# A change to a kernel

A Trainium2 kernel in Tile for eight cores. Each change is traced through the code before it is run; then its result is given, and at the end why.

## The inputs

From the reference program:

~~~python
D_MODEL = 1024
BATCH = 1
SEQ = 1024
DEPTH = 1
MIX_WIDTH = D_MODEL
ATTN_WIDTH = MIX_WIDTH // 2
POOL_WIDTH = MIX_WIDTH - ATTN_WIDTH
HEAD_DIM = 64
N_HEADS = ATTN_WIDTH // HEAD_DIM
POOL_WINDOWS = (2, 4, 8, 16)
N_POOL_GROUPS = len(POOL_WINDOWS)
POOL_GROUP = POOL_WIDTH // N_POOL_GROUPS
D_FF = 4 * D_MODEL
PLE_DIM = 256
Q_BLOCK = 128
LN_EPS = 1e-5
RMS_EPS = 1e-6
DN_ALPHA = float((2 * DEPTH) ** 0.25)
DN_BETA = float((8 * DEPTH) ** -0.25)
PROJ_WIDTH = 3 * ATTN_WIDTH + POOL_WIDTH
kernel_name = "hymba_stickbreak_pool_deepnorm"
_first_inputs = setup_float32
_narrow_inputs = setup_float32
~~~

The reference program's inputs, by name, type and shape, before any split over the cores:

~~~text
x: bfloat16 [1, 1024, 1024]
p: bfloat16 [1, 1, 1024, 256]
emb_ln_g: bfloat16 [1024]
emb_ln_b: bfloat16 [1024]
w_in: bfloat16 [1, 1024, 2048]
attn_out_g: bfloat16 [1, 512]
w_pool: bfloat16 [1, 4, 128, 128]
pool_scale: bfloat16 [1, 512]
w_out: bfloat16 [1, 1024, 1024]
ln1_g: bfloat16 [1, 1024]
ln1_b: bfloat16 [1, 1024]
w_up: bfloat16 [1, 1024, 4096]
w_down: bfloat16 [1, 4096, 1024]
ln2_g: bfloat16 [1, 1024]
ln2_b: bfloat16 [1, 1024]
w_ple: bfloat16 [1, 256, 1024]
w_ple_gate: bfloat16 [1, 1024, 1024]
ln3_g: bfloat16 [1, 1024]
ln3_b: bfloat16 [1, 1024]
~~~

## The kernel

This version passes the check below.

~~~python
import concourse.bass as bass
from concourse import mybir
BF = mybir.dt.bfloat16
F32 = mybir.dt.float32
AF = mybir.ActivationFunctionType
OP = mybir.AluOpType
ALPHA = float(2 ** 0.25)
LN_EPS = 1e-5
RMS_EPS = 1e-6
CORES = [list(range(8))]
ROW = ("core_a", "core_b", "hbm")
def input_shard_spec():
    return {"p": (None, None, ROW, None)}
def kernel(tc, ins, outs):
    nc = tc.nc
    out = outs[0]
    pid = nc.partition_id()
    x = ins["x"][0]
    w_in = ins["w_in"][0]
    w_out = ins["w_out"][0]
    w_up = ins["w_up"][0]
    w_down = ins["w_down"][0]
    w_gate = ins["w_ple_gate"][0]
    w_ple = ins["w_ple"][0]
    cp = tc.alloc_tile_pool(name="const", bufs=1)
    wp = tc.alloc_tile_pool(name="weights", bufs=1)
    sp = tc.alloc_tile_pool(name="work", bufs=1)
    ap = tc.alloc_tile_pool(name="attn", bufs=1)
    nsm = [4]
    pp = tc.alloc_tile_pool(name="psum", bufs=1, space=bass.MemoryType.PSUM)
    def big():
        return pp.tile([128, 1024], F32, name="big", tag="big", bufs=1)
    def tps():
        return pp.tile([128, 8, 128], BF, name="tps", tag="tps", bufs=2)
    def small():
        return pp.tile([128, 512], F32, name="sm", tag="sm", bufs=nsm[0])
    def halves():
        return [pp.tile([128, 512], F32, name="half", tag="half", bufs=4) for _ in range(2)]
    ET = mybir.EngineType
    ms = tc.manual_schedule(engines={ET.PE, ET.Activation, ET.DVE, ET.Pool, ET.SP})
    ms.__enter__()
    warm = cp.tile([128, 512], BF, name="warm")
    nc.vector.memset(warm[:], 0.0)
    dum = cp.tile([128, 1], F32, name="dum")
    nc.scalar.activation(dum[:], warm[:, 0:1], AF.Sigmoid)
    cnt = ap.tile([128, 128], F32, name="cnt", tag="b", bufs=3)
    nc.gpsimd.iota(cnt[:], pattern=[[1, 128]], base=1, channel_multiplier=0, allow_small_or_imprecise_dtypes=True)
    ball = ap.tile([128, 4, 3, 128], BF, name="ball")
    band = ap.tile([128, 3, 128], BF, name="band")
    inv = ap.tile([128, 128], F32, name="inv", tag="b", bufs=3)
    nc.vector.reciprocal(out=inv[:], in_=cnt[:])
    for g, w in enumerate((2, 4, 8, 16)):
        nc.vector.tensor_scalar(out=ball[:, g, 2], in0=inv[:], scalar1=1.0 / w, scalar2=None, op0=OP.max)
    ident = cp.tile([128, 128], BF, name="ident")
    nc.gpsimd.memset(ident[:], 0.0)
    nc.gpsimd.affine_select(out=ident[:], in_=ident[:], pattern=[[-1, 128]], compare_op=OP.not_equal,
                            fill=1.0, base=0, channel_multiplier=1)
    neghalf = cp.tile([128, 8], F32, name="neghalf")
    nc.gpsimd.memset(neghalf[:], -0.5)
    def rsqrt(dst, var, eps):
        nc.gpsimd.tensor_scalar(out=dst, in0=var, scalar1=eps, scalar2=None, op0=OP.add)
        return nc.gpsimd.tensor_tensor(out=dst, in0=dst, in1=neghalf[:, 0:dst.shape[1]], op=OP.pow)
    def rstd_of(mv):
        rstd = sp.tile([128, 1], F32, name="rstd", bufs=2)
        nc.vector.tensor_scalar(out=rstd[:], in0=mv[:, 1:2], scalar1=LN_EPS, scalar2=None, op0=OP.add)
        i = nc.gpsimd.tensor_tensor(out=rstd[:], in0=rstd[:], in1=neghalf[:, 0:1], op=OP.pow)
        return rstd, i
    xin = [ap.tile([128, 1024], BF, name="xin", bufs=8) for _ in range(8)]
    xr = x.rearrange("(t p) d -> p t d", p=128)
    wq = ap.tile([128, 8, 4, 64], BF, name="wq", tag="b", bufs=3)
    w_in_r = w_in.rearrange("(k p) (s h c) -> p k s h c", p=128, s=4, h=8)
    VEC = [("emb_ln_g", 8), ("emb_ln_b", 8), ("ln1_g", 8), ("ln1_b", 8), ("ln2_g", 8), ("ln2_b", 8),
           ("attn_out_g", 4), ("pool_scale", 4)]
    vrows = [ap.tile([16, 128], BF, name="vrows0"), ap.tile([40, 128], BF, name="vrows1")]
    def vload(eng, i):
        name, n = VEC[i]
        r0 = sum(m for _, m in VEC[(0 if i < 2 else 2):i])
        src = ins[name][:] if name.startswith("emb") else ins[name][0]
        eng.dma_start(out=vrows[i >= 2][r0:r0 + n, :], in_=src.rearrange("(k p) -> k p", p=128))
    def wqload(eng, sec):
        eng.dma_start(out=wq[:, :, sec, :],
                      in_=w_in_r[:, :, sec, bass.ds(pid, 1), :].rearrange("p k h c -> p k (h c)"))
    BC = ["emb_ln_g", "emb_ln_b", "ln1_g", "ln1_b", "ln2_g", "ln2_b", "ln3_g", "ln3_b"]
    brow = cp.tile([8, 1024], BF, name="brow")
    def rowload(eng, i):
        src = ins[BC[i]][:] if i < 2 else ins[BC[i]][0]
        eng.dma_start(out=brow[i:i + 1, :], in_=src.unsqueeze(0))
    vload(nc.scalar, 0)
    vload(nc.scalar, 1)
    nc.sync.dma_start(out=xin[0][:], in_=xr[:, 0])
    xown = sp.tile([128, 1024], BF, name="xown")
    nc.sync.dma_start(out=xown[:], in_=x[bass.ds(pid * 128, 128), :])
    wqload(nc.sync, 0)
    wqload(nc.scalar, 2)
    wqload(nc.sync, 1)
    wqload(nc.scalar, 3)
    for t in range(1, 4):
        nc.sync.dma_start(out=xin[t][:], in_=xr[:, t])
    def stats(src):
        st = sp.tile([128, 2, 6], F32, name="st", bufs=2)
        for h in range(2):
            nc.vector.bn_stats(out=st[:, h], in_=src[:, h * 512:(h + 1) * 512])
        mv = sp.tile([128, 2], F32, name="mv", bufs=2)
        nc.vector.bn_aggr(out=mv[:], in_=st[:])
        rstd, i = rstd_of(mv)
        return mv, rstd, i
    def dep(a, b, why):
        tc.add_manual_dep(a.ins, b.ins.name,
                          mybir.DependencyInfo(mybir.DependencyClass.Sync, mybir.DependencyReason.DATA), reason=why)
    mv0, rstd0, stat_i = stats(xown)
    rstds = ap.tile([128, 8, 1], F32, name="rstds")
    with tc.collective(replica_groups=CORES, shared_outs=[rstds[:]], sems=1) as cc:
        (r,) = cc.sems
        n = cc.remote_dma_broadcast_einops(rstds[:], rstd0[:], remote_sem=r, repeat="R p f -> S p R f")
        cc.wait_inc(r, n, acquire=[rstds[:]])
    for t in range(4, 8):
        i = nc.sync.dma_start(out=xin[t][:], in_=xr[:, t])
        if t == 4:
            dep(i, stat_i, "the statistics travel first")
    for i in range(8):
        rowload(nc.sync, i)
    for i in range(2, 8):
        vload(nc.sync, i)
    wpl = cp.tile([64, 8, 128], BF, name="wpl")
    nc.sync.dma_start(out=wpl[:], in_=ins["w_pool"][0].rearrange("g (h c) d -> c (g h) d", h=2))
    pown = sp.tile([128, 256], BF, name="pown")
    nc.sync.dma_start(out=pown[:], in_=ins["p"][0, 0])
    wo = wp.tile([128, 8, 1024], BF, name="wo", tag="wo")
    wu = wp.tile([128, 8, 4096], BF, name="wu", tag="wu")
    wl = wp.tile([128, 2, 1024], BF, name="wl")
    chain = []
    def wload(dst, src):
        i = nc.sync.dma_start(out=dst, in_=src)
        if len(chain) >= 3:
            dep(i, chain[-3], "limit weight loads in flight")
        chain.append(i)
        return i
    sel = cp.tile([8, 8, 128], BF, name="sel")
    bc = {}
    def bcast(i, scale):
        bc[BC[i]] = (ap if i < 2 else cp).tile([128, 1024], BF, name="bc_" + BC[i])
        for h in range(2):
            hs = slice(h * 512, (h + 1) * 512)
            ps = small()
            nc.tensor.matmul(ps[:], lhsT=sel[:, i], rhs=brow[:, hs], start=True, stop=True)
            nc.scalar.activation(bc[BC[i]][:, hs], ps[:], AF.Copy, scale=scale)
    w_out_r = w_out.rearrange("(k p) n -> p k n", p=128)
    for k in (4, 6, 0, 2):
        wload(wo[:, k:k + 2], w_out_r[:, k:k + 2])
    wload(wl[:], w_ple.rearrange("(k p) n -> p k n", p=128))
    w_up_r = w_up.rearrange("(k p) n -> p k n", p=128)
    def upload(j):
        return wload(wu[:, :, j * 256:(j + 1) * 256], w_up_r[:, :, j * 256:(j + 1) * 256])
    for j in range(6):
        upload(j)
    mask = cp.tile([128, 128], BF, name="mask")
    qkT = ap.tile([128, 1024], BF, name="qkT")
    kT0 = ap.tile([128, 1024], BF, name="kT0")
    def build_bands():
        for g, w in enumerate((2, 4, 8, 16)):
            nc.gpsimd.memset(ball[:, g, 0:2], 1.0 / w)
        for g, w in enumerate((2, 4, 8, 16)):
            for m in (0, 2):
                nc.gpsimd.affine_select(out=ball[:, g, m], in_=ball[:, g, m], pattern=[[1, 128]],
                                        compare_op=OP.is_ge, fill=0.0, base=0, channel_multiplier=-1)
                nc.gpsimd.affine_select(out=ball[:, g, m], in_=ball[:, g, m], pattern=[[-1, 128]],
                                        compare_op=OP.is_ge, fill=0.0, base=w - 1, channel_multiplier=1)
            nc.gpsimd.affine_select(out=ball[:, g, 1], in_=ball[:, g, 1], pattern=[[-1, 128]], compare_op=OP.is_ge,
                                    fill=0.0, base=w - 1 - 128, channel_multiplier=1)
        nc.gpsimd.memset(mask[:], 0.0)
        nc.gpsimd.affine_select(out=mask[:], in_=mask[:], pattern=[[-1, 128]], compare_op=OP.is_gt,
                                fill=-1e30, base=0, channel_multiplier=1)
        nc.gpsimd.tensor_copy(out=band[:], in_=ball[:, bass.ds(pid // 2, 1)].rearrange("p o m t -> p (o m) t"))
        for m in (0, 2):
            nc.gpsimd.tensor_tensor(out=band[:, m], in0=band[:, m], in1=ident[:], op=OP.subtract)
    qkvu = ap.tile([128, 8, 256], BF, name="qkvu")
    send_d = ap.tile([64, 8, 128], BF, name="send_d")
    send_o = ap.tile([128, 8, 64], BF, name="send_o")
    oraw = ap.tile([128, 8, 64], F32, name="oraw")
    ss = ap.tile([128, 8], F32, name="ss")
    rr = ap.tile([128, 8], F32, name="rr")
    foldb = ap.tile([128, 256], F32, name="foldb")
    wqc = ap.tile([128, 8, 256], BF, name="wqc")
    xTs, ws, wTs = {}, {}, {}
    col = {}
    def vectors(part, names):
        m = sum(n for _, n in names)
        vps = tps()
        nc.tensor.transpose(vps[:, 0, 0:m], vrows[part][:], ident[0:m, 0:m])
        vf = cp.tile([128, m], F32, name="vT%d" % part)
        nc.vector.tensor_copy(out=vf[:], in_=vps[:, 0, 0:m])
        o = 0
        for name, n in names:
            col[name] = vf[:, o:o + n]
            o += n
    def warmup(n):
        wps = big()
        for i in range(n):
            nc.tensor.matmul(wps[:, 0:512], lhsT=warm[:, 0:128], rhs=warm[:], start=True, stop=True)
    def keep_warm(n):
        wps = small()
        for i in range(n):
            nc.tensor.matmul(wps[:], lhsT=warm[:, 0:128], rhs=warm[:], start=True, stop=True)
    def fold_in():
        gb = ap.tile([128, 2, 8, 128], BF, name="gb", tag="E", bufs=3)
        nc.scalar.copy(out=gb[:, 0], in_=col["emb_ln_g"].unsqueeze(2).to_broadcast([128, 8, 128]))
        nc.vector.tensor_copy(out=gb[:, 1], in_=col["emb_ln_b"].unsqueeze(2).to_broadcast([128, 8, 128]))
        build_bands()
        fold = small()
        wqf = wq[:].rearrange("p k s c -> p k (s c)")
        for k in range(8):
            nc.tensor.matmul(fold[:, 0:256], lhsT=gb[:, 0, k], rhs=wqf[:, k], start=(k == 0), stop=(k == 7))
        foldm = ap.tile([128, 256], BF, name="foldm")
        nc.scalar.activation(foldm[:], fold[:, 0:256], AF.Copy, scale=1.0 / 1024)
        fold2 = small()
        for k in range(8):
            nc.tensor.matmul(fold2[:, 0:256], lhsT=gb[:, 1, k], rhs=wqf[:, k], start=(k == 0), stop=(k == 7))
        for k in range(8):
            nc.vector.tensor_scalar(out=wqc[:, k], in0=wqf[:, k], scalar1=col["emb_ln_g"][:, k:k + 1], scalar2=None,
                                    op0=OP.mult)
        for k in (0, 4):
            nc.vector.tensor_tensor(out=wqc[:, k:k + 4], in0=wqc[:, k:k + 4],
                                    in1=foldm[:].unsqueeze(1).to_broadcast([128, 4, 256]), op=OP.subtract)
        nc.scalar.copy(out=foldb[:], in_=fold2[:, 0:256])
    def load_x(t):
        tp = tps()
        for k in range(8):
            nc.tensor.transpose(tp[:, k], xin[t][:, k * 128:(k + 1) * 128], ident[:])
        xTs[t] = ap.tile([128, 8, 128], BF, name="xTa", bufs=3)
        nc.scalar.copy(out=xTs[t][:], in_=tp[:])
    pqs = {}
    def project(t):
        pqs[t] = small()
        for k in range(8):
            nc.tensor.matmul(pqs[t][:, 0:256], lhsT=xTs[t][:, k], rhs=wqc[:, k], start=(k == 0), stop=(k == 7))
    def project_out(t):
        nc.vector.scalar_tensor_tensor(out=qkvu[:, t], in0=pqs[t][:, 0:256], scalar=rstds[:, t], in1=foldb[:],
                                       op0=OP.mult, op1=OP.add)
    def qk(t):
        tq = tps()
        nc.tensor.transpose(tq[:, 0], qkvu[:, t, 0:128], ident[:])
        nc.tensor.transpose(tq[:, 1], qkvu[:, t, 64:192], ident[:])
        cs = slice(t * 128, (t + 1) * 128)
        nc.vector.tensor_copy(out=qkT[:, cs], in_=tq[:, 0])
        nc.vector.tensor_copy(out=kT0[0:64, cs], in_=tq[0:64, 1])
    def pooldiff(t0):
        pd = small()
        for t in range(t0, t0 + 4):
            dst = pd[0:64, (t - t0) * 128:(t - t0 + 1) * 128]
            nc.tensor.matmul(dst, lhsT=qkvu[:, t, 192:256], rhs=band[:, 2 if t == 0 else 0], start=True,
                             stop=(t == 0))
            if t > 0:
                nc.tensor.matmul(dst, lhsT=qkvu[:, t - 1, 192:256], rhs=band[:, 1], start=False, stop=True)
        nc.scalar.copy(out=send_d[:, t0:t0 + 4].rearrange("p a b -> p (a b)"), in_=pd[0:64, :])
    def cuts(t, np):
        N = 128 * (t + 1)
        np = np or (1 if N <= 512 else 2)
        c = [N * i // np // 128 * 128 for i in range(np)] + [N]
        return N, [(c[i], c[i + 1]) for i in reversed(range(np))]
    bs = {}
    def scores(t, np=None):
        N, parts = cuts(t, np)
        z = big()
        for c0 in reversed(range(0, N, 512)):
            c1 = min(N, c0 + 512)
            nc.tensor.matmul(z[:, c0:c1], lhsT=qkT[:, t * 128:(t + 1) * 128], rhs=kT0[:, c0:c1], start=True,
                             stop=(c1 != N))
            if c1 == N:
                nc.tensor.matmul(z[:, N - 128:N], lhsT=ident[:], rhs=mask[:], start=False, stop=True)
        b = ap.tile([128, 1024], F32, name="b", bufs=3)
        for lo, hi in parts:
            nc.scalar.activation(b[:, lo:hi], z[:, lo:hi], AF.Sigmoid, scale=-0.125)
        bs[t] = b
    def weigh(t, np=None):
        N, parts = cuts(t, np)
        b = bs[t]
        E = ap.tile([128, 1025], F32, name="E", tag="E", bufs=3)
        w = ap.tile([128, 1024], BF, name="w", tag="w", bufs=4)
        nc.gpsimd.memset(E[:, N:N + 1], 1.0)
        for lo, hi in parts:
            rb = b[:, lo:hi][:, ::-1]
            nc.vector.tensor_tensor_scan(E[:, lo:hi][:, ::-1], rb, rb, 1.0 if hi == N else E[:, hi:hi + 1],
                                         OP.mult, OP.bypass)
            eng = nc.vector if np == 4 and lo == 0 else nc.gpsimd
            eng.tensor_tensor(out=w[:, lo:hi], in0=E[:, lo + 1:hi + 1], in1=E[:, lo:hi], op=OP.subtract)
        ws[t] = w
    def wtrans(t, np=1):
        w = ws[t]
        wT = ap.tile([128, 8, 128], BF, name="wT", bufs=3)
        n = (t + 1) // np
        for i in reversed(range(np)):
            if np > 1:
                keep_warm(2)
            tw = tps()
            for kb in reversed(range(i * n, (i + 1) * n)):
                nc.tensor.transpose(tw[:, kb], w[:, kb * 128:(kb + 1) * 128], ident[:])
            if np > 1 and i % 2 == 0:
                nc.vector.tensor_copy(out=wT[:, i * n:(i + 1) * n], in_=tw[:, i * n:(i + 1) * n])
            else:
                nc.scalar.copy(out=wT[:, i * n:(i + 1) * n], in_=tw[:, i * n:(i + 1) * n])
        wTs[t] = wT
    def attend(t):
        po = small()
        for kb in reversed(range(t + 1)):
            nc.tensor.matmul(po[:, 0:64], lhsT=wTs[t][:, kb], rhs=qkvu[:, kb, 128:192], start=(kb == t),
                             stop=(kb == 0))
        sq = ap.tile([128, 64], BF, name="sq", bufs=2)
        nc.scalar.activation(sq[:], po[:, 0:64], AF.Square, scale=0.125, accum_out=ss[:, t:t + 1])
        nc.scalar.copy(out=oraw[:, t], in_=po[:, 0:64])
    rcv_d = sp.tile([64, 8, 128], BF, name="rcv_d")
    rcv_o = sp.tile([128, 8, 64], BF, name="rcv_o")
    nx = sp.tile([128, 1024], BF, name="nx")
    res = sp.tile([128, 1024], BF, name="res")
    def norm(dst, src, mv, rstd):
        nc.vector.tensor_scalar(out=dst, in0=src, scalar1=mv[:, 0:1], scalar2=rstd[:], op0=OP.subtract, op1=OP.mult)
    def affine(dst, nrm, g, b):
        nc.gpsimd.tensor_tensor(out=dst, in0=nrm, in1=bc[g][:], op=OP.mult)
        nc.gpsimd.tensor_tensor(out=dst, in0=dst, in1=bc[b][:], op=OP.add)
    nc.scalar.copy(out=sel[:], in_=ident[0:8, 0:8].unsqueeze(2).to_broadcast([8, 8, 128]))
    warmup(7)
    load_x(0)
    vectors(0, VEC[:2])
    warmup(6)
    load_x(1)
    nc.gpsimd.memset(kT0[64:128, :].bitcast(F32), 0.0)
    fold_in()
    for i in range(12):
        if i >= 7:
            keep_warm(3)
        if i < 8:
            project(i)
        if 0 <= i - 1 < 8:
            qk(i - 1)
        if i < 8:
            project_out(i)
        if i + 2 < 8:
            load_x(i + 2)
        if 0 <= i - 4 < 7:
            wtrans(i - 4)
        if 0 <= i - 5 < 7:
            attend(i - 5)
        if 0 <= i - 1 < 8:
            scores(i - 1, 4 if i == 8 else None)
        if i == 9:
            cx = tc.collective(replica_groups=CORES, shared_outs=[rcv_d[:], rcv_o[:]], sems=2)
            cc = cx.__enter__()
            rd, ro = cc.sems
            nd = cc.remote_dma_broadcast_einops(rcv_d[:], send_d[:], remote_sem=rd, rearrange="R p S f -> S p R f")
            rsqrt(rr[:, 0:4], ss[:, 0:4], RMS_EPS)
        if 0 <= i - 2 < 8:
            weigh(i - 2, 4 if i == 9 else None)
        if i in (5, 8):
            pooldiff((i - 5) // 3 * 4)
        if i == 2:
            norm(nx[:], xown[:], mv0, rstd0)
        if i == 8:
            vectors(1, VEC[2:])
    wtrans(7, 4)
    rsqrt(rr[:, 4:7], ss[:, 4:7], RMS_EPS)
    attend(7)
    rsqrt(rr[:, 7:8], ss[:, 7:8], RMS_EPS)
    nc.vector.tensor_tensor(out=send_o[:, 0:7], in0=oraw[:, 0:7],
                            in1=rr[:, 0:7].unsqueeze(2).to_broadcast([128, 7, 64]), op=OP.mult)
    last_o = nc.vector.tensor_scalar(out=send_o[:, 7], in0=oraw[:, 7], scalar1=rr[:, 7:8], scalar2=None,
                                     op0=OP.mult)
    no = cc.remote_dma_broadcast_einops(rcv_o[:], send_o[:], remote_sem=ro, rearrange="R p S f -> S p R f")
    bcast(0, ALPHA)
    bcast(1, ALPHA)
    nc.vector.tensor_tensor(out=res[:], in0=nx[:], in1=bc["emb_ln_g"][:], op=OP.mult)
    nc.vector.tensor_tensor(out=res[:], in0=res[:], in1=bc["emb_ln_b"][:], op=OP.add)
    cc.wait_inc(rd, nd, acquire=[rcv_d[:]])
    cc.wait_inc(ro, no, acquire=[rcv_o[:]])
    cx.__exit__(None, None, None)
    dep(upload(6), last_o, "the heads travel first")
    for j in range(7, 16):
        upload(j)
    ap.release()
    pp.release()
    nsm[0] = 2
    pp = tc.alloc_tile_pool(name="psum2", bufs=1, space=bass.MemoryType.PSUM, reuse_waits="tile")
    dp = tc.alloc_tile_pool(name="wdown", bufs=1, reuse_waits="tile")
    wd = dp.tile([128, 32, 1024], BF, name="wd")
    wg = wp.tile([128, 8, 1024], BF, name="wg", tag="wo")
    w_down_r = w_down.rearrange("(k p) n -> p k n", p=128)
    for j in range(16):
        wload(wd[:, 2 * j:2 * j + 2], w_down_r[:, 2 * j:2 * j + 2])
    w_gate_r = w_gate.rearrange("(k p) n -> p k n", p=128)
    for k in range(0, 8, 2):
        wload(wg[:, k:k + 2], w_gate_r[:, k:k + 2])
    def add_res(ps):
        for h in range(2):
            hs = slice(h * 512, (h + 1) * 512)
            nc.tensor.matmul(ps[h][:], lhsT=ident[:], rhs=res[:, hs], start=True, stop=False)
    def ln(ps, g, b):
        st = sp.tile([128, 2, 6], F32, name="st", bufs=2)
        for h in range(2):
            nc.vector.bn_stats(out=st[:, h], in_=ps[h][:])
        mv = sp.tile([128, 2], F32, name="mv", bufs=2)
        nc.vector.bn_aggr(out=mv[:], in_=st[:])
        rstd, _ = rstd_of(mv)
        nmr = sp.tile([128, 1], F32, name="nmr", bufs=2)
        nc.vector.scalar_tensor_tensor(out=nmr[:], in0=mv[:, 0:1], scalar=-1.0, in1=rstd[:], op0=OP.mult,
                                       op1=OP.mult)
        nrm = [dp.tile([128, 512], BF, name="nrm", tag="nrm", bufs=2) for _ in range(2)]
        norm(nrm[0][:], ps[0][:], mv, rstd)
        nc.scalar.activation(nrm[1][:], ps[1][:], AF.Identity, bias=nmr[:], scale=rstd[:])
        xT = [dp.tile([128, 4, 128], BF, name="xT", tag="xT", bufs=2) for _ in range(2)]
        for h in range(2):
            tn = tps()
            for k in range(4):
                nc.tensor.transpose(tn[:, k], nrm[h][:, k * 128:(k + 1) * 128], ident[:])
            for k in range(4):
                c = h * 4 + k
                if h:
                    nc.scalar.activation(xT[h][:, k], tn[:, k], AF.Identity, bias=col[b][:, c:c + 1],
                                         scale=col[g][:, c:c + 1])
                else:
                    nc.vector.tensor_scalar(out=xT[h][:, k], in0=tn[:, k], scalar1=col[g][:, c:c + 1],
                                            scalar2=col[b][:, c:c + 1], op0=OP.mult, op1=OP.add)
        return nrm, [xT[k // 4][:, k % 4] for k in range(8)]
    def new_res(nrm, g, b):
        for h in range(2):
            hs = slice(h * 512, (h + 1) * 512)
            nc.gpsimd.tensor_tensor(out=res[:, hs], in0=nrm[h][:], in1=bc[g][:, hs], op=OP.mult)
            nc.gpsimd.tensor_tensor(out=res[:, hs], in0=res[:, hs], in1=bc[b][:, hs], op=OP.add)
    yT = sp.tile([128, 4, 128], BF, name="yT")
    py = small()
    for g in range(4):
        for h in range(2):
            nc.tensor.matmul(py[:, g * 128:(g + 1) * 128], lhsT=wpl[:, 2 * g + h], rhs=rcv_d[:, 2 * g + h],
                             start=(h == 0), stop=(h == 1))
    for g in range(4):
        nc.vector.tensor_scalar(out=yT[:, g], in0=py[:, g * 128:(g + 1) * 128],
                                scalar1=col["pool_scale"][:, g:g + 1], scalar2=None, op0=OP.mult)
    tpp = tps()
    for k in range(2):
        nc.tensor.transpose(tpp[:, k], pown[:, k * 128:(k + 1) * 128], ident[:])
    pT = sp.tile([128, 2, 128], BF, name="pT")
    nc.vector.tensor_copy(out=pT[:], in_=tpp[:, 0:2])
    pl = halves()
    for h in range(2):
        for k in range(2):
            nc.tensor.matmul(pl[h][:], lhsT=pT[:, k], rhs=wl[:, k, h * 512:(h + 1) * 512],
                             start=(k == 0), stop=(k == 1))
    ple = sp.tile([128, 1024], BF, name="ple")
    for h in range(2):
        nc.scalar.copy(out=ple[:, h * 512:(h + 1) * 512], in_=pl[h][:])
    pm = halves()
    add_res(pm)
    for h in range(2):
        for g in range(4):
            nc.tensor.matmul(pm[h][:], lhsT=yT[:, g], rhs=wo[:, 4 + g, h * 512:(h + 1) * 512],
                             start=False, stop=False)
    keep_warm(4)
    to = tps()
    rof = rcv_o[:].rearrange("p r f -> p (r f)")
    for k in range(4):
        nc.tensor.transpose(to[:, k], rof[:, k * 128:(k + 1) * 128], ident[:])
    oT = sp.tile([128, 4, 128], BF, name="oT")
    for k in range(4):
        nc.vector.tensor_scalar(out=oT[:, k], in0=to[:, k], scalar1=col["attn_out_g"][:, k:k + 1],
                                scalar2=None, op0=OP.mult)
    for h in range(2):
        for k in range(4):
            nc.tensor.matmul(pm[h][:], lhsT=oT[:, k], rhs=wo[:, k, h * 512:(h + 1) * 512],
                             start=False, stop=(k == 3))
    keep_warm(10)
    n1, x1T = ln(pm, "ln1_g", "ln1_b")
    hT = dp.tile([128, 32, 128], BF, name="hT")
    for j in range(4):
        ph = halves()
        for f in range(8):
            ff = j * 8 + f
            for k in range(8):
                nc.tensor.matmul(ph[f // 4][:, f % 4 * 128:(f % 4 + 1) * 128], lhsT=wu[:, k, ff * 128:(ff + 1) * 128], rhs=x1T[k],
                                 start=(k == 0), stop=(k == 7))
        for h in range(2):
            rl = dp.tile([128, 512], BF, name="rl", bufs=2)
            nc.scalar.activation(rl[:], ph[h][:], AF.Relu)
            dst = hT[:, j * 8 + h * 4:j * 8 + h * 4 + 4].rearrange("p a b -> p (a b)")
            nc.vector.tensor_tensor(out=dst, in0=rl[:], in1=rl[:], op=OP.mult)
        bcast(2 + j, ALPHA)
        if j == 1:
            new_res(n1, "ln1_g", "ln1_b")
    pdn = halves()
    for h, k in [(h, k) for k in range(28) for h in range(2)] + [(h, k) for h in range(2) for k in range(28, 32)]:
        nc.tensor.matmul(pdn[h][:], lhsT=hT[:, k], rhs=wd[:, k, h * 512:(h + 1) * 512], start=(k == 0),
                         stop=(k == 31))
        if k == 27:
            nc.tensor.matmul(pdn[h][:], lhsT=ident[:], rhs=res[:, h * 512:(h + 1) * 512], start=False, stop=False)
            bcast(6 + h, 1.0)
    keep_warm(10)
    n2, x2T = ln(pdn, "ln2_g", "ln2_b")
    new_res(n2, "ln2_g", "ln2_b")
    pg = halves()
    r3 = dp.tile([128, 1024], F32, name="r")
    for h in range(2):
        hs = slice(h * 512, (h + 1) * 512)
        for k in range(8):
            nc.tensor.matmul(pg[h][:], lhsT=x2T[k], rhs=wg[:, k, hs], start=(k == 0), stop=(k == 7))
        sg = dp.tile([128, 512], BF, name="sg", tag="rl", bufs=2)
        nc.scalar.activation(sg[:], pg[h][:], AF.Sigmoid)
        sgm = dp.tile([128, 512], BF, name="sgm", bufs=2)
        nc.vector.tensor_tensor(out=sgm[:], in0=sg[:], in1=ple[:, hs], op=OP.mult)
        nc.vector.tensor_tensor(out=r3[:, hs], in0=res[:, hs], in1=sgm[:], op=OP.add)
    mv, rstd, _ = stats(r3)
    n3 = dp.tile([128, 1024], BF, name="n3")
    norm(n3[:], r3[:], mv, rstd)
    y = sp.tile([128, 1024], BF, name="nx")
    nc.vector.tensor_tensor(out=y[:], in0=n3[:], in1=bc["ln3_g"][:], op=OP.mult)
    nc.vector.tensor_tensor(out=y[:], in0=y[:], in1=bc["ln3_b"][:], op=OP.add)
    ms.__exit__(None, None, None)
    every = wp.tile([128, 8, 1024], BF, name="every", tag="wu")
    with tc.collective(replica_groups=CORES, shared_outs=[every[:]], sems=1) as cc:
        (r,) = cc.sems
        n = cc.remote_dma_broadcast_einops(every[:], y[:], remote_sem=r, repeat="R p f -> S p R f")
        cc.wait_inc(r, n, acquire=[every[:]])
    nc.sync.dma_start(out=out[0].rearrange("(r p) f -> p r f", p=128), in_=every[:])
    for pool in (pp, dp, sp, wp, cp):
        pool.release()
~~~

## The check

Each version is built for the chip and then run in the instruction-level simulator with its race detector on. The run must end, and the outputs must be finite and agree with the reference within bounds. A version can fail by a data race, a semaphore race, a deadlock, NaN or inf, wrong values, a read of memory that it has not written, or a refusal by the build. The simulator fills memory that was never written with NaN and refuses most reads of bytes that still belong to an earlier tile. Tile gives a tile its slot at its first write; tiles of one tag take their slots in the order in which the code first writes them, while other ready work may be reordered; a deadlock over slots is found when the kernel is built.

## Change 1, to the kernel above

~~~diff
--- before.py
+++ after.py
@@ -1,5 +1,7 @@
 import concourse.bass as bass
 from concourse import mybir
+from concourse.libnrt import PhysicalAddress, logical_to_physical_core_id
+from concourse.replica_groups import get_dma_mask_from_physical
 BF = mybir.dt.bfloat16
 F32 = mybir.dt.float32
 AF = mybir.ActivationFunctionType
@@ -69,24 +71,16 @@
     xr = x.rearrange("(t p) d -> p t d", p=128)
     wq = ap.tile([128, 8, 4, 64], BF, name="wq", tag="b", bufs=3)
     w_in_r = w_in.rearrange("(k p) (s h c) -> p k s h c", p=128, s=4, h=8)
-    VEC = [("emb_ln_g", 8), ("emb_ln_b", 8), ("ln1_g", 8), ("ln1_b", 8), ("ln2_g", 8), ("ln2_b", 8),
-           ("attn_out_g", 4), ("pool_scale", 4)]
-    vrows = [ap.tile([16, 128], BF, name="vrows0"), ap.tile([40, 128], BF, name="vrows1")]
-    def vload(eng, i):
-        name, n = VEC[i]
-        r0 = sum(m for _, m in VEC[(0 if i < 2 else 2):i])
-        src = ins[name][:] if name.startswith("emb") else ins[name][0]
-        eng.dma_start(out=vrows[i >= 2][r0:r0 + n, :], in_=src.rearrange("(k p) -> k p", p=128))
+    BC = ["emb_ln_g", "emb_ln_b", "ln1_g", "ln1_b", "ln2_g", "ln2_b", "ln3_g", "ln3_b"]
+    brow = cp.tile([9, 1024], BF, name="brow")
+    def rowload(eng, i):
+        src = ins[BC[i]][:] if i < 2 else ins[BC[i]][0]
+        eng.dma_start(out=brow[i:i + 1, :], in_=src.unsqueeze(0))
     def wqload(eng, sec):
         eng.dma_start(out=wq[:, :, sec, :],
                       in_=w_in_r[:, :, sec, bass.ds(pid, 1), :].rearrange("p k h c -> p k (h c)"))
-    BC = ["emb_ln_g", "emb_ln_b", "ln1_g", "ln1_b", "ln2_g", "ln2_b", "ln3_g", "ln3_b"]
-    brow = cp.tile([8, 1024], BF, name="brow")
-    def rowload(eng, i):
-        src = ins[BC[i]][:] if i < 2 else ins[BC[i]][0]
-        eng.dma_start(out=brow[i:i + 1, :], in_=src.unsqueeze(0))
-    vload(nc.scalar, 0)
-    vload(nc.scalar, 1)
+    rowload(nc.scalar, 0)
+    rowload(nc.scalar, 1)
     nc.sync.dma_start(out=xin[0][:], in_=xr[:, 0])
     xown = sp.tile([128, 1024], BF, name="xown")
     nc.sync.dma_start(out=xown[:], in_=x[bass.ds(pid * 128, 128), :])
@@ -113,14 +107,12 @@
         (r,) = cc.sems
         n = cc.remote_dma_broadcast_einops(rstds[:], rstd0[:], remote_sem=r, repeat="R p f -> S p R f")
         cc.wait_inc(r, n, acquire=[rstds[:]])
+    kT0 = ap.tile([128, 1024], BF, name="kT0")
+    stat_i = nc.gpsimd.memset(kT0[64:128, :].bitcast(F32), 0.0)
     for t in range(4, 8):
         i = nc.sync.dma_start(out=xin[t][:], in_=xr[:, t])
         if t == 4:
             dep(i, stat_i, "the statistics travel first")
-    for i in range(8):
-        rowload(nc.sync, i)
-    for i in range(2, 8):
-        vload(nc.sync, i)
     wpl = cp.tile([64, 8, 128], BF, name="wpl")
     nc.sync.dma_start(out=wpl[:], in_=ins["w_pool"][0].rearrange("g (h c) d -> c (g h) d", h=2))
     pown = sp.tile([128, 256], BF, name="pown")
@@ -142,7 +134,7 @@
         for h in range(2):
             hs = slice(h * 512, (h + 1) * 512)
             ps = small()
-            nc.tensor.matmul(ps[:], lhsT=sel[:, i], rhs=brow[:, hs], start=True, stop=True)
+            nc.tensor.matmul(ps[:], lhsT=sel[:, i], rhs=brow[0:8, hs], start=True, stop=True)
             nc.scalar.activation(bc[BC[i]][:, hs], ps[:], AF.Copy, scale=scale)
     w_out_r = w_out.rearrange("(k p) n -> p k n", p=128)
     for k in (4, 6, 0, 2):
@@ -151,11 +143,14 @@
     w_up_r = w_up.rearrange("(k p) n -> p k n", p=128)
     def upload(j):
         return wload(wu[:, :, j * 256:(j + 1) * 256], w_up_r[:, :, j * 256:(j + 1) * 256])
+    for i in range(2, 8):
+        rowload(nc.sync, i)
+    nc.sync.dma_start(out=brow[8:9, 0:512], in_=ins["attn_out_g"][0].unsqueeze(0))
+    nc.sync.dma_start(out=brow[8:9, 512:1024], in_=ins["pool_scale"][0].unsqueeze(0))
     for j in range(6):
         upload(j)
     mask = cp.tile([128, 128], BF, name="mask")
     qkT = ap.tile([128, 1024], BF, name="qkT")
-    kT0 = ap.tile([128, 1024], BF, name="kT0")
     def build_bands():
         for g, w in enumerate((2, 4, 8, 16)):
             nc.gpsimd.memset(ball[:, g, 0:2], 1.0 / w)
@@ -183,16 +178,16 @@
     wqc = ap.tile([128, 8, 256], BF, name="wqc")
     xTs, ws, wTs = {}, {}, {}
     col = {}
-    def vectors(part, names):
-        m = sum(n for _, n in names)
+    def vectors(names):
+        m = len(names)
         vps = tps()
-        nc.tensor.transpose(vps[:, 0, 0:m], vrows[part][:], ident[0:m, 0:m])
-        vf = cp.tile([128, m], F32, name="vT%d" % part)
-        nc.vector.tensor_copy(out=vf[:], in_=vps[:, 0, 0:m])
-        o = 0
-        for name, n in names:
-            col[name] = vf[:, o:o + n]
-            o += n
+        vv = vps[:, :, 0:m]
+        for k in range(8):
+            nc.tensor.transpose(vv[:, k], brow[0:m, k * 128:(k + 1) * 128], ident[0:m, 0:m])
+        vf = cp.tile([128, m, 8], F32, name="vT%d" % m)
+        nc.vector.tensor_copy(out=vf[:].rearrange("p m k -> p k m"), in_=vv)
+        for i, name in enumerate(names):
+            col[name] = vf[:, i]
     def warmup(n):
         wps = big()
         for i in range(n):
@@ -212,6 +207,7 @@
             nc.tensor.matmul(fold[:, 0:256], lhsT=gb[:, 0, k], rhs=wqf[:, k], start=(k == 0), stop=(k == 7))
         foldm = ap.tile([128, 256], BF, name="foldm")
         nc.scalar.activation(foldm[:], fold[:, 0:256], AF.Copy, scale=1.0 / 1024)
+        load_x(1)
         fold2 = small()
         for k in range(8):
             nc.tensor.matmul(fold2[:, 0:256], lhsT=gb[:, 1, k], rhs=wqf[:, k], start=(k == 0), stop=(k == 7))
@@ -316,13 +312,10 @@
     def affine(dst, nrm, g, b):
         nc.gpsimd.tensor_tensor(out=dst, in0=nrm, in1=bc[g][:], op=OP.mult)
         nc.gpsimd.tensor_tensor(out=dst, in0=dst, in1=bc[b][:], op=OP.add)
-    nc.scalar.copy(out=sel[:], in_=ident[0:8, 0:8].unsqueeze(2).to_broadcast([8, 8, 128]))
-    warmup(7)
+    warmup(9)
+    vectors(BC[:2])
     load_x(0)
-    vectors(0, VEC[:2])
     warmup(6)
-    load_x(1)
-    nc.gpsimd.memset(kT0[64:128, :].bitcast(F32), 0.0)
     fold_in()
     for i in range(12):
         if i >= 7:
@@ -351,10 +344,13 @@
             weigh(i - 2, 4 if i == 9 else None)
         if i in (5, 8):
             pooldiff((i - 5) // 3 * 4)
+        if i == 8:
+            nc.scalar.copy(out=sel[:], in_=ident[0:8, 0:8].unsqueeze(2).to_broadcast([8, 8, 128]))
         if i == 2:
             norm(nx[:], xown[:], mv0, rstd0)
         if i == 8:
-            vectors(1, VEC[2:])
+            vectors(BC + ["half"])
+            col["attn_out_g"], col["pool_scale"] = col["half"][:, 0:4], col["half"][:, 4:8]
     wtrans(7, 4)
     rsqrt(rr[:, 4:7], ss[:, 4:7], RMS_EPS)
     attend(7)
@@ -492,8 +488,12 @@
     keep_warm(10)
     n2, x2T = ln(pdn, "ln2_g", "ln2_b")
     new_res(n2, "ln2_g", "ln2_b")
+    every = wp.tile([128, 2, 8, 512], BF, name="every", tag="wu")
+    cx = tc.collective(replica_groups=CORES, shared_outs=[every[:]], sems=2)
+    cc = cx.__enter__()
     pg = halves()
-    r3 = dp.tile([128, 1024], F32, name="r")
+    r3 = [dp.tile([128, 512], F32, name="r", bufs=2) for _ in range(2)]
+    st = sp.tile([128, 2, 6], F32, name="st", bufs=2)
     for h in range(2):
         hs = slice(h * 512, (h + 1) * 512)
         for k in range(8):
@@ -502,19 +502,40 @@
         nc.scalar.activation(sg[:], pg[h][:], AF.Sigmoid)
         sgm = dp.tile([128, 512], BF, name="sgm", bufs=2)
         nc.vector.tensor_tensor(out=sgm[:], in0=sg[:], in1=ple[:, hs], op=OP.mult)
-        nc.vector.tensor_tensor(out=r3[:, hs], in0=res[:, hs], in1=sgm[:], op=OP.add)
-    mv, rstd, _ = stats(r3)
-    n3 = dp.tile([128, 1024], BF, name="n3")
-    norm(n3[:], r3[:], mv, rstd)
-    y = sp.tile([128, 1024], BF, name="nx")
-    nc.vector.tensor_tensor(out=y[:], in0=n3[:], in1=bc["ln3_g"][:], op=OP.mult)
-    nc.vector.tensor_tensor(out=y[:], in0=y[:], in1=bc["ln3_b"][:], op=OP.add)
+        nc.vector.tensor_tensor(out=r3[h][:], in0=res[:, hs], in1=sgm[:], op=OP.add)
+        nc.vector.bn_stats(out=st[:, h], in_=r3[h][:])
+    mv = sp.tile([128, 2], F32, name="mv", bufs=2)
+    nc.vector.bn_aggr(out=mv[:], in_=st[:])
+    rstd, _ = rstd_of(mv)
+    nmr = sp.tile([128, 1], F32, name="nmr", bufs=2)
+    nc.vector.scalar_tensor_tensor(out=nmr[:], in0=mv[:, 0:1], scalar=-1.0, in1=rstd[:], op0=OP.mult, op1=OP.mult)
+    n3 = [dp.tile([128, 512], BF, name="n3", bufs=2) for _ in range(2)]
+    y = [dp.tile([128, 512], BF, name="y", bufs=2) for _ in range(2)]
+    nc.scalar.activation(n3[1][:], r3[1][:], AF.Identity, bias=nmr[:], scale=rstd[:])
+    norm(n3[0][:], r3[0][:], mv, rstd)
+    for h in range(2):
+        hs = slice(h * 512, (h + 1) * 512)
+        nc.vector.tensor_tensor(out=y[h][:], in0=n3[h][:], in1=bc["ln3_g"][:, hs], op=OP.mult)
+        nc.vector.tensor_tensor(out=y[h][:], in0=y[h][:], in1=bc["ln3_b"][:, hs], op=OP.add)
     ms.__exit__(None, None, None)
-    every = wp.tile([128, 8, 1024], BF, name="every", tag="wu")
-    with tc.collective(replica_groups=CORES, shared_outs=[every[:]], sems=1) as cc:
-        (r,) = cc.sems
-        n = cc.remote_dma_broadcast_einops(every[:], y[:], remote_sem=r, repeat="R p f -> S p R f")
-        cc.wait_inc(r, n, acquire=[every[:]])
-    nc.sync.dma_start(out=out[0].rearrange("(r p) f -> p r f", p=128), in_=every[:])
+    for arm in tc.SwitchCoreId([ET.Pool], n=128):
+        rank = arm.logical % 8
+        root = PhysicalAddress.from_phys(logical_to_physical_core_id(arm.logical - rank, 0))
+        masks = [get_dma_mask_from_physical(logical_to_physical_core_id(arm.logical - rank + i, 0), root.phys)
+                 for i in range(8)]
+        for h in range(2):
+            if rank:
+                cc.remote_dma(every[:, h, rank], y[h][:], remote_sem=cc.sems[h], pid=root.pnc,
+                              routing_id=root.rid, dma_engine_mask=masks[rank])
+            else:
+                if h == 0:
+                    cc.wait_entry_barrier(synchronizes=[every[:]])
+                cc.wait_inc(cc.sems[h], sum(bin(m).count("1") for m in masks[1:]), acquire=[every[:, h]])
+    cx.__exit__(None, None, None)
+    out_r = out[0].rearrange("(r p) (h f) -> p h r f", p=128, h=2)
+    for h in range(2):
+        nc.sync.dma_start(out=out_r[:, h, 0], in_=y[h][:])
+    for h in range(2):
+        nc.sync.dma_start(out=out_r[:, h, 1:8], in_=every[:, h, 1:8])
     for pool in (pp, dp, sp, wp, cp):
         pool.release()
~~~

### Trace

1. The hunks in order.
 - Imports: two modules with physical-core helpers.
 - `vrows`, `VEC`, `vload` go; `brow` becomes `[9, 1024]`, with rows 0 and 1 loaded on the ACT queue.
 - `kT0` and its memset move up; `stat_i` is rebound to that memset.
 - Rows 2..8 of `brow` load on SP after the `wo` and `wl` loads; `bcast` reads `brow[0:8, hs]`.
 - `vectors` makes eight transposes into one `tps` bank; new tags `vT2`, `vT9`.
 - `load_x(1)` moves inside `fold_in`; `sel` is filled at i == 8.
 - `r3`, `n3`, `y` become halves in `dp`. `every` is `[128, 2, 8, 512]` on tag `wu`, with two semaphores.
 - The last broadcast becomes sends to one root inside `SwitchCoreId`; the output store is split in four.

2. `vectors(BC[:2])`: m = 2. Each transpose takes `brow[0:2, k*128:(k+1)*128]` and writes `vps[:, k, 0:2]`, at byte 256k of one 2 KiB bank. For k = 0, 3, 7 the starts are 0, 768 and 1792, all 4-byte aligned. At m = 9 the count is odd. The Trainium skill's PSUM page says a 2-byte transpose writes pairs, and an odd count zeroes the half-word after the last element. That is slot 9 of the 128-slot block, which the copy of `vps[:, :, 0:m]` never reads. Every element read has been written.

3. Are the columns right? `vf[p, i, k]` is `brow[i, k*128+p]`, so `col[name] = vf[:, i]` has shape [128, 8], as `fold_in` and `ln` use it. Row 8 holds `attn_out_g` in columns 0..511 and `pool_scale` in 512..1023. Hence `col["half"][:, 0:4]` and `[:, 4:8]` are the two vectors. Rows 0..8 all have a load in the text before `vectors(BC + ["half"])`, and Tile orders each load before the read.

4. `sel` is written at i == 8 and first read by `bcast(0, ALPHA)`, after the loop. Its matmul contracts K = 8 against `brow[0:8, hs]`; row 8 stays out. `bcast` is consistent.

5. Can the rebound `stat_i` make a cycle? The load of `xin[4]` waits for the Pool memset, which follows the `rstds` collective. That needs only `xown`, queued on SP earlier. Later SP loads sit behind it, but none feeds `rstds`. No cycle. The memset writes partitions 64..127 of `kT0` and `qk` writes 0..63, so all rows exist before `scores`.

6. `load_x(1)` inside `fold_in`: `tps` slots go to vectors, x0, x1 in turn, with two buffers. The vectors copy on DVE and the x0 copy on ACT depend on nothing later. `project(1)` comes after `fold_in`. Closed.

7. Space with `dp` live, in bytes per partition padded to 32.
 - `cp`: 1024+32+256+32+2048+2048+2048+256+64+288+12288 = 20384.
 - `wp`: 16384+65536+4096 = 86016.
 - `sp`: 14336 for the large tiles plus 320 for `rstd`, `st`, `mv`, `nmr` = 14656.
 - `dp`: 65536+2048+2048+8192+2048+4096+2048+2048+2048 = 90112.
 - The total is 211168, against about 208 KiB = 212992 once the descriptor scratch is taken off. It fits by about 1,700 bytes. In the `ap` phase the change is negative apart from 128 bytes of `vT`.

8. The tail in halves: for h = 0 and 1, `r3[h]` is written, then `bn_stats` fills `st[:, h]`. `bn_aggr` follows both. ACT computes r·rstd − mean·rstd for half 1 and DVE the same for half 0. `y[h]` then takes gain and bias from `bc["ln3_g"][:, hs]`, filled by `bcast(6 + h, 1.0)` with h = 0, 1. The values agree with the older form.

9. The slot of `every`: tag `wu`, 16384 of 65536 bytes. The last read of `wu` is the up-projection, before the collective is entered, so no peer may write before the release and entry. The collective that root and senders enter stands for that order; the internals of `cc.remote_dma` are not printed.

10. Semaphores. On a chip with logical cores 0..7, rank 0 runs two waits and ranks 1..7 each send two halves. Semaphore h at the root gains the popcount of `masks[rank]` from seven senders; the wait is `sum(bin(m).count("1") for m in masks[1:])`. Half 0 and half 1 use separate semaphores, so neither fills the other's count. Whether each engine posts exactly one lies in unseen code. Ranks 1..7 receive no increment and make no data wait.

11. Destinations: rank 3 writes `every[:, h, 3]` with `pid=root.pnc`, so the bytes change on the root alone. On rank 0, blocks 1..7 are written for both h, and block 0 is not. The stores respect that: `out_r[:, h, 0]` comes from `y[h]` and `out_r[:, h, 1:8]` from `every[:, h, 1:8]`. The root's output is right.

12. What do ranks 1..7 read? The two `nc.sync.dma_start(out=out_r[:, h, 1:8], in_=every[:, h, 1:8])` stand outside the switch, so every core runs them. On rank 3 the only line naming `every` as a destination is its send, which lands at the root. The removed line `cc.remote_dma_broadcast_einops(every[:], y[:], ...)` wrote all eight blocks on every core; nothing replaces it there. The bytes still hold `wu` columns loaded by `upload`. Seven cores thus read 14 × 512 elements per partition that no write under the name `every` produced.

13. Could something hide it? The root's `wait_inc(... acquire=[every[:, h]])` is in the rank 0 arm only. If ranks 1..7's outputs were not compared, wrong values there would not matter, but the read itself still takes place, and the stated check refuses most reads of an earlier tile's bytes. Also, block 0 of those ranks' output receives their own `y`, not rank 0's. Whether entering a collective with `shared_outs` marks the bytes as owned is not printed.

14. Weighing: vectors, folding, space and the split tail hold up. The fault is the store of `every` on the seven non-root cores, met on every schedule at the end of the kernel. The read precedes any comparison of outputs, so it ranks first. The uncertainty is whether the simulator polices those cores. The forecast is a read of another tile's data.

Verdict before the run: it reads memory that it has not written, or goes out of bounds (chance of passing: 42 in 100).

### Result

The version read memory that it had not written, or went out of bounds.

~~~text
concourse.bass_interp.WorkerFailure: Worker process crashed during simulation: 2 (exit code 1), 3 (exit code 1), 4 (exit code 1), 5 (exit code 1), 6 (exit code 1), 7 (exit code 1), 8 (exit code 1)
Worker 2 raised RuntimeError: Attempt to read data for sbuf tensor every_1453 (id: 141) accessed memory that's potentially conflicting with
- wu_186 (line 121, id: 33)
(The other workers' errors are in this exception's `raised`, and on stderr.)
~~~

## Trying a fix

Step 12 found it: the stores of `every[:, h, 1:8]` run everywhere, while sends fill only the root. Workers 2 to 8 match seven non-root cores; `every_1453` (id 141) meets `wu_186` (id 33). Broadcasting each half supplies all eight blocks everywhere, block 0 included.

~~~diff
--- before.py
+++ after.py
@@ -519,23 +519,11 @@
         nc.vector.tensor_tensor(out=y[h][:], in0=y[h][:], in1=bc["ln3_b"][:, hs], op=OP.add)
     ms.__exit__(None, None, None)
-    for arm in tc.SwitchCoreId([ET.Pool], n=128):
-        rank = arm.logical % 8
-        root = PhysicalAddress.from_phys(logical_to_physical_core_id(arm.logical - rank, 0))
-        masks = [get_dma_mask_from_physical(logical_to_physical_core_id(arm.logical - rank + i, 0), root.phys)
-                 for i in range(8)]
-        for h in range(2):
-            if rank:
-                cc.remote_dma(every[:, h, rank], y[h][:], remote_sem=cc.sems[h], pid=root.pnc,
-                              routing_id=root.rid, dma_engine_mask=masks[rank])
-            else:
-                if h == 0:
-                    cc.wait_entry_barrier(synchronizes=[every[:]])
-                cc.wait_inc(cc.sems[h], sum(bin(m).count("1") for m in masks[1:]), acquire=[every[:, h]])
+    for h in range(2):
+        n = cc.remote_dma_broadcast_einops(every[:, h], y[h][:], remote_sem=cc.sems[h], repeat="R p f -> S p R f")
+        cc.wait_inc(cc.sems[h], n, acquire=[every[:, h]])
     cx.__exit__(None, None, None)
     out_r = out[0].rearrange("(r p) (h f) -> p h r f", p=128, h=2)
     for h in range(2):
-        nc.sync.dma_start(out=out_r[:, h, 0], in_=y[h][:])
-    for h in range(2):
-        nc.sync.dma_start(out=out_r[:, h, 1:8], in_=every[:, h, 1:8])
+        nc.sync.dma_start(out=out_r[:, h], in_=every[:, h])
     for pool in (pp, dp, sp, wp, cp):
         pool.release()
~~~

Each core now receives eight blocks of each half, and each store waits for its own semaphore's full count, 16 by repeat=. No tile grows, so the space total of step 7 stands. The two halves and two semaphores remain. The new risk is a broadcast into a slice of a shared output, or a race elsewhere that the crash hid; the earlier two-broadcast collective has the same form, which outweighs it. Chance of passing: 82 in 100.

The patched version passed the check.

The pass confirms that every core's stores now read bytes of `every` that broadcasts wrote, and that a broadcast into the slice `every[:, h]` builds; the patched version was not run on a chip. It cures the fault on the seven non-root cores. It gives up the gather to one root, so the two added imports are now unused. "the same form" is too strong: the earlier collective uses `rearrange=` and whole tiles.

## Why change 1 failed

The rule comes from the stated check: most reads of bytes that still belong to an earlier tile are refused, and the message shows that this one is. Before the change the broadcast with `repeat=` wrote all eight blocks of `every` on every core, ahead of the store. Waiting could not replace it: the join pads the seven cores up to the root's count, which supplies order but no data.

On a chip (not run) those cores would copy stale weights into blocks 1 to 7 of their own output, and their own `y` into block 0, while the root's output would be right.

The trace in hindsight. The forecast was right, for the right cause: step 12 decided it. Step 10 is false twice. "rank 0 runs two waits": `wait_inc` executes nothing by default; it holds later uses of the acquired bytes. Ranks 1..7 "make no data wait": the join pads them to the largest count, and their stores of `every` after it wait for that. Step 8 slips in one name: the bias of `y[h]` comes from `bc["ln3_b"][:, hs]`, not from `bc["ln3_g"]`. The space sum recounts to 211168 bytes, about 1,700 free, and 14 × 512 elements is right. Steps 9, 10 and 13 lean on unprinted internals. The failing run settles two doubts: non-root cores are policed, and `shared_outs` does not make the bytes count as written. Whether the outputs of those cores are compared stays open, since the patched version makes them all right.

To carry over. When a broadcast to all cores becomes a send to one root, list the reads of the destination tile that every core still executes, and check that each core has a write of those bytes, since a padded wait supplies none.
